# A change to a kernel

A Trainium2 kernel in raw Bass. Each change is traced through the code before it is run; then its result is given, and at the end why.

## The inputs

From the reference program:

~~~python
D_MODEL = 1024
BATCH = 1
SEQ = 512
DEPTH = 2
CHUNK = 64
N_META = 16
EPS = 1e-6
NEG = -1e30
D_FF = 2816
MIX_A = D_MODEL // 2
CONV_W = 3
B_HEADS = 8
B_KV_HEADS = 2
B_GROUP = B_HEADS // B_KV_HEADS
B_HEAD_DIM = 64
WINDOW = 128
WINDOW_CHUNKS = WINDOW // CHUNK
N_BUCKETS = 32
MAX_DIST = 128
POOL_WIDTH = D_MODEL // 2
POOL_GROUPS = 4
POOL_GROUP_DIM = POOL_WIDTH // POOL_GROUPS
POOL_WINDOWS = (2, 4, 8, 16)
M_HEADS = 4
M_HEAD_DIM = 128
M_WIDTH = M_HEADS * M_HEAD_DIM
N_EVEN = (DEPTH + 1) // 2
N_ODD = DEPTH // 2
EV_IN = 3 * MIX_A + B_HEADS * B_HEAD_DIM + 2 * B_KV_HEADS * B_HEAD_DIM
EV_CAT = MIX_A + B_HEADS * B_HEAD_DIM
OD_IN = POOL_WIDTH + 4 * M_WIDTH + 2 * M_HEADS
OD_CAT = POOL_WIDTH + M_WIDTH
kernel_name = 'hybrid_conv_swa_pool_mlstm_macaron'
_drawn_inputs = setup_inputs
def setup_inputs(seed: int = 0) -> dict:
    key = jax.random.key(seed)
    ks = jax.random.split(key, 17)
    f32 = jnp.float32
    def nrm(k, shape, s):
        return jax.random.normal(k, shape, f32) * s
    x = nrm(ks[0], (BATCH, SEQ, D_MODEL), 1.0)
    meta_tokens = nrm(ks[1], (N_META, D_MODEL), 1.0)
    rel_bias = nrm(ks[2], (N_BUCKETS, B_HEADS), 0.3)
    norm_gains = 1.0 + nrm(ks[3], (DEPTH, 3, D_MODEL), 0.02)
    final_norm = 1.0 + nrm(ks[4], (D_MODEL,), 0.02)
    ffn_w_gate = nrm(ks[5], (DEPTH, 2, D_MODEL, D_FF), D_MODEL ** -0.5)
    ffn_w_up = nrm(ks[6], (DEPTH, 2, D_MODEL, D_FF), D_MODEL ** -0.5)
    ffn_w_down = nrm(ks[7], (DEPTH, 2, D_FF, D_MODEL), D_FF ** -0.5)
    ev_w_in = nrm(ks[8], (N_EVEN, D_MODEL, EV_IN), D_MODEL ** -0.5)
    ev_conv_w = nrm(ks[9], (N_EVEN, CONV_W, MIX_A), CONV_W ** -0.5)
    ev_sinks = nrm(ks[10], (N_EVEN, B_HEADS), 0.5)
    ev_w_out = nrm(ks[11], (N_EVEN, EV_CAT, D_MODEL), EV_CAT ** -0.5)
    od_w_in = nrm(ks[12], (N_ODD, D_MODEL, OD_IN), D_MODEL ** -0.5)
    f_bias = jnp.broadcast_to(jnp.linspace(3.0, 6.0, M_HEADS, dtype=f32), (N_ODD, M_HEADS))
    od_b_gates = jnp.concatenate([jnp.zeros((N_ODD, M_HEADS), f32), f_bias], axis=-1) \
        + nrm(ks[13], (N_ODD, 2 * M_HEADS), 0.1)
    od_pool_w = nrm(ks[14], (N_ODD, POOL_GROUPS, POOL_GROUP_DIM, POOL_GROUP_DIM), POOL_GROUP_DIM ** -0.5)
    od_pool_scale = 0.5 + nrm(ks[15], (N_ODD, POOL_WIDTH), 0.05)
    od_w_out = nrm(ks[16], (N_ODD, OD_CAT, D_MODEL), OD_CAT ** -0.5)
    return {'x': x, 'meta_tokens': meta_tokens, 'rel_bias': rel_bias, 'norm_gains': norm_gains,
            'final_norm': final_norm, 'ffn_w_gate': ffn_w_gate, 'ffn_w_up': ffn_w_up, 'ffn_w_down': ffn_w_down,
            'ev_w_in': ev_w_in, 'ev_conv_w': ev_conv_w, 'ev_sinks': ev_sinks, 'ev_w_out': ev_w_out,
            'od_w_in': od_w_in, 'od_b_gates': od_b_gates, 'od_pool_w': od_pool_w,
            'od_pool_scale': od_pool_scale, 'od_w_out': od_w_out}
def setup_inputs(seed=0):
    import zlib
    import numpy as np
    out = dict(_drawn_inputs(seed))
    spreads = {}
    factors = {'final_norm': 2.871, 'ev_sinks': 8.0, 'od_pool_scale': 3.196}
    for name, (base, spread) in spreads.items():
        noise = np.random.default_rng([zlib.crc32(name.encode()), seed]).standard_normal(out[name].shape)
        drawn = base * np.exp(spread * noise) if base else spread * noise
        out[name] = __import__('jax').numpy.asarray(drawn.astype(out[name].dtype))
    for name, factor in factors.items():
        out[name] = (out[name] * factor).astype(out[name].dtype)
    return out
~~~

## The kernel

This version passes the check below. Parts that the changes do not touch are left out, as marked.

~~~python
import concourse.bass as bass
from concourse import mybir
from contextlib import ExitStack
F32 = mybir.dt.float32
F32R = mybir.dt.float32r
ALU = mybir.AluOpType
ACT = mybir.ActivationFunctionType
AX = mybir.AxisListType
P = 128
D_MODEL = 1024
D_FF = 2816
N_META = 16
SEQ = 512
L = N_META + SEQ
# ... lines 15 to 17 left out
FT = D_FF // P
HALF = L // 2
BACK = 256
FRONT = L - BACK
RING = 4
CW = 8 * P
# ... lines 24 to 26 left out
PASS_F0 = (0, 10)
PASS_F = (10, 12)
# ... lines 29 to 33 left out
B11, B12, T1, B21, B22, T3, T2, T4 = range(8)
HIGH_AT = {B11: 0, T1: 1, B22: 2, T3: 3, T2: 4, T4: 5}
# ... lines 36 to 41 left out
CHUNK, TILE, COUNT = {}, {}, {}
_n = _t = 0
for _name, _chunks, _tiles in RING_STAGES:
    CHUNK[_name], TILE[_name], COUNT[_name] = _n, _t, _chunks
    _n, _t = _n + _chunks, _t + _tiles
CHUNKS, TILES = _n, _t
GROUP, PASS_OF = {}, {}
_n = 0
for _q in range(4):
    for _p in range(2):
        _count = (PASS_F[_p] - (STD_F if (_q, _p) == (0, 0) else 0)) // 2
        GROUP[_q, _p] = (_n, _count)
        for _g in range(_n, _n + _count):
            PASS_OF[_g] = (_q, _p)
        _n += _count
def down_name(q, p):
    return f"ffn{q}" + "ab"[p]
def group_f(g):
    q, p = PASS_OF[g]
    return PASS_F0[p] + (STD_F if (q, p) == (0, 0) else 0) + 2 * (g - GROUP[q, p][0])
def raw_slot(kind, g):
# ... lines 63 to 68 stand in the diff
    return RING_FORMS.index("s1" if leads(g) and kind == "s3" else kind)
def form_slot(kind, g):
    if kind == "a11":
        return 4
    if kind == ("s1" if leads(g) else "s3"):
        return 5
    return (CHUNK[down_name(*PASS_OF[g])] + ring_place(kind, g)) % RING
RAW_COUNT, RAW_BEFORE = {}, {}
_held, _loads = {}, [0] * RING
def _placed(key, slot):
    RAW_BEFORE[key] = _held.get(slot)
    _loads[slot] += 1
    RAW_COUNT[key] = 16 * _loads[slot]
    _held[slot] = key
for _name, _chunks, _tiles in RING_STAGES:
    if _name[:3] == "ffn" and _name[4] in "ab":
        _first, _count = GROUP[int(_name[3]), "ab".index(_name[4])]
# ... lines 86 to 97 left out
def tiles_before(tile, slot=None):
    slot = acc_slot(tile) if slot is None else slot
# ... lines 100 to 105 left out
MH = 4
# ... lines 107 to 124 left out
def trunk(nc, x_dram, gains, w_gu, w_dn, ev_in, ev_out, od_in, od_out, conv_w, sinks, rel_bias, gate_b, pool_w,
          pool_scale, ident_in, onehot_in, causal_in, sel_in, out):
    table_dram = nc.dram_tensor("bias_table", [P, 8, TABLE], F32, kind="Internal").ap()
    with ExitStack() as ctx:
        def sb(name, shape, dt=F32):
            return ctx.enter_context(nc.sbuf_tensor(name, shape, dt))
# ... lines 131 to 137 stand in the diff
        wl = sb("wl", [P, 6, CW], F32R)
# ... lines 139 to 150 stand in the diff
        causal = sb("causal", [P, P])
        g_sb = sb("g_sb", [P, 7 * KT])
        ones = sb("ones", [P, P])
        ident = sb("ident", [P, P])
        rb_far = sb("rb_far", [P, 8])
        sink_sb = sb("sink_sb", [P, 8])
        conv_sb = sb("conv_sb", [P, 12])
        pools_sb = sb("pools_sb", [P, 4])
        gateb_sb = sb("gateb_sb", [P, 1])
        root_warm = sb("root_warm", [P, 16])
        eps_sb = sb("eps_sb", [P, 1])
        row = L * 4
        ff_at = (nc.sbuf_base + 31) // 32 * 32
        ff = sb("ff", [P, 8, 4, HALF])
        hs_at = (nc.sbuf_base + 31) // 32 * 32
        hs = sb("hs", [P, PASS_F[1], 2, L], F32R)
        fh_at = (nc.sbuf_base + 31) // 32 * 32
        fh = sb("fh", [P, 6, 4, HALF], F32R)
        fh_end = fh_at + 6 * 4 * HALF * 4
        fl = nc.alloc_sbuf_tensor_at("fl", [P, 8, 4, HALF], F32R, offset=ff_at)
# ... lines 171 to 233 left out
        cols = od0("cols", [P, 8, MH])
# ... lines 235 to 242 left out
        psum = ctx.enter_context(nc.psum_tensor("psum", [P, 8, 512], F32))
# ... lines 244 to 246 left out
        raw_in = [sem(f"raw_in{j}") for j in range(RING)]
        table_out, bias_in, odd_in, stored = sem("table_out"), sem("bias_in"), sem("odd_in"), sem("stored")
        ones_set = sem("ones_set")
        table_done, table_ready = sem("table_done"), sem("table_ready")
        wh_ready, wl_ready, chunk_done = sem("wh_ready"), sem("wl_ready"), sem("chunk_done")
        acc_free = sem("acc_free")
# ... lines 253 to 256 left out
        silu_ready, hh_ready, hl_ready = sem("silu_ready"), sem("hh_ready"), sem("hl_ready")
# ... lines 258 to 280 left out
        p1_done, p2_done, p3_done, p4_done = sem("p1_done"), sem("p2_done"), sem("p3_done"), sem("p4_done")
        p5_done, p6_done, p7_done = sem("p5_done"), sem("p6_done"), sem("p7_done")
        p1_copied, u_copied, p7_out, u_out = sem("p1_copied"), sem("u_copied"), sem("p7_out"), sem("u_out")
        c22_out, a_out, c21_out, b_scaled, b_up = sem("c22_out"), sem("a_out"), sem("c21_out"), sem("b_scaled"), sem("b_up")
        silu_a, silu_b, high_a, high_b = sem("silu_a"), sem("silu_b"), sem("high_a"), sem("high_b")
        xg_ready, t1_ready, t2_ready, t_ready = sem("xg_ready"), sem("t1_ready"), sem("t2_ready"), sem("t_ready")
        first_high, others_high, t1_negative = sem("first_high"), sem("others_high"), sem("t1_negative")
# ... lines 288 to 293 stand in the diff
        def halves(ap2d, real):
            return (ap2d[:, N_META:L] if real else ap2d[:, 0:L]).rearrange("p (h t) -> p h t", h=2)
        def width(real):
            return BACK if real else HALF
        def std_product(f):
            return up2 if f == STD_F - 1 else up[:, :]
        def acc(slot, real=False):
            return psum[:, 2 * slot, 0:SEQ] if real else psum[:, 2 * slot:2 * slot + 2, 0:HALF]
        def parts(slot, real=False):
            if real:
                return [(psum[:, 2 * slot, 0:SEQ], slice(N_META, L))]
            return [(psum[:, 2 * slot + j, 0:HALF], slice(HALF * j, HALF * (j + 1))) for j in range(2)]
# ... lines 306 to 308 left out
            return psum[:, 2 * slot + 1, BACK * part:BACK * (part + 1)]
        def f32(ap):
            return ap.bitcast(F32)
        def ss_part(part):
# ... lines 313 to 318 stand in the diff
            return name == "od_out" or name[:4] == "ffn3"
        def store(queue, first, count, a, b):
            dst = out[first:first + count, :, a - N_META:b - N_META].rearrange("m p t -> p m t")
            queue.dma_start(dst, x[:, first:first + count, a:b]).then_inc(stored, 16)
        @block.sync
        def _(sp):
            def freed(key):
# ... lines 326 to 328 left out
                if before in RAW_COUNT and not isinstance(before, tuple):
                    sp.wait_ge(wl_ready, before + 1)
# ... lines 331 to 334 left out
                elif kind == "a21":
                    sp.wait_ge(s3_low if leads(g) else s1_low, g + 1)
                elif kind == "a22":
                    sp.wait_ge(a22_low, g + 1)
                else:
                    sp.wait_ge(s4_sum, g + 1)
                    sp.wait_ge(p2_done, 2 * g + 2)
            def load(n, src, cols=CW):
                slot = n % RING
                freed(n)
                sp.dma_start(raw[:, slot, 0:cols], src).then_inc(raw_in[slot], 16)
            def group_loads(q, p):
                first, count = GROUP[q, p]
                for g in range(first, first + count):
                    for kind in QUARTERS:
# ... lines 350 to 353 left out
                        sp.dma_start(raw[:, slot, :].rearrange("p (s c) -> p s c", s=2),
                                     w_gu[at:at + 2, :, half:half + 512].rearrange("s p c -> p s c")).then_inc(raw_in[slot], 16)
            def down_loads(q, p, order):
                base, wide = CHUNK[down_name(q, p)], PASS_F[p] // 2
                for i, m in enumerate(order):
                    if (q, p) == (0, 0):
                        sp.wait_ge(table_kept, 1)
                        sp.dma_start(bass.AP(tensor=table_dram.tensor, offset=TABLE * i, ap=[[TABLE, 1], [8 * TABLE, P], [1, TABLE]]),
                                     sq[i:i + 1, 0:TABLE].unsqueeze(1).to_broadcast([1, P, TABLE])).then_inc(table_out, 16)
# ... lines 363 to 365 left out
            sp.dma_start(raw[:, 0, 0:CW // 2], w_gu[0, :, 0:CW // 2]).then_inc(half_in, 16)
            for m in range(KT):
                if m == 2:
                    sp.dma_start(raw[:, 0, CW // 2:CW], w_gu[0, :, CW // 2:CW]).then_inc(raw_in[0], 16)
# ... lines 370 to 388 left out
            sp.wait_ge(table_out, 16 * 8)
            sp.wait_ge(chunk_done, CHUNK["ev_in"])
# ... lines 391 to 410 left out
            sp.wait_ge(chunk_done, CHUNK["od_in"])
# ... lines 412 to 435 left out
        def _(act):
            def high(n):
                slot = n % RING
                act.wait_ge(raw_in[slot], RAW_COUNT[n])
                for (q, p), (first, count) in GROUP.items():
                    at = n - CHUNK[down_name(q, p)]
                    if 0 <= at < RING:
                        form = (p6_done, p5_done, p3_done, p4_done)[at]
# ... lines 444 to 450 stand in the diff
            warmed = [0]
            def warm(function):
                at = warmed[0]
# ... lines 454 to 456 left out
            def ring_done(kind, g):
                q, p = PASS_OF[g]
                if leads(g):
                    act.wait_ge(chunk_done, CHUNK[down_name(q, p)] - RING + ring_place(kind, g) + 1)
            def high_a11(g):
                act.wait_ge(raw_in[raw_slot("a11", g)], RAW_COUNT["a11", g])
                if g:
                    act.wait_ge(p1_done, 2 * g)
                act.activation(wh[:, 4, :], raw_quarter("a11", g), ACT.Copy).then_inc(a11_high, 1)
            def high_s3(g):
                act.wait_ge(s3_sum, g + 1)
                if leads(g):
# ... lines 469 to 471 left out
                    act.activation(wh[:, form_slot("s3", g), :], raw_quarter("a21", g), ACT.Copy).then_inc(s3_high, 1)
                else:
                    act.activation(wh[:, 5, :], ws[:, 5, :], ACT.Copy).then_inc(s3_high, 1)
            def high_s2(g):
# ... lines 476 to 479 left out
                act.activation(wh[:, form_slot("s2", g), :], raw_quarter("a11", g), ACT.Copy).then_inc(s2_high, 1)
            def high_s1(g):
                act.wait_ge(s1_sum, g + 1)
                if leads(g):
                    act.activation(wh[:, 5, :], ws[:, 5, :], ACT.Copy).then_inc(s1_high, 1)
                else:
                    act.wait_ge(p7_done if leads(g - 1) else p5_done, 2 * g)
                    act.activation(wh[:, form_slot("s1", g), :], raw_quarter("a21", g), ACT.Copy).then_inc(s1_high, 1)
            def high_s4(g):
                act.wait_ge(s4_sum, g + 1)
                act.activation(wh[:, form_slot("s4", g), :], ws[:, form_slot("s4", g), :], ACT.Copy).then_inc(s4_high, 1)
            def high_a22(g):
                ring_done("a22", g)
                act.wait_ge(raw_in[raw_slot("a22", g)], RAW_COUNT["a22", g])
# ... lines 494 to 499 stand in the diff
                at = B11 if m < 4 else B21
                act.activation(ff[:, at:at + 2, m % 4, 0:width(real)], halves(x[:, m, :], real), ACT.Copy,
                               scale=gain(v, m)).then_inc(xg_ready, 1)
            def first_forms(q, j, real):
                w = width(real)
                act.wait_ge(t1_ready, 4 * q + j + 1)
                act.activation(fh[:, 0:2, j, 0:w], ff[:, B11:T1 + 1:2, j, 0:w], ACT.Copy).then_inc(first_high, 1)
                act.activation(ff[:, T2, j, 0:w], ff[:, T1, j, 0:w], ACT.Copy, scale=-1.0).then_inc(t1_negative, 1)
            def other_forms(q, j, real):
                w = width(real)
                act.wait_ge(t_ready, 4 * q + j + 1)
                act.activation(fh[:, 2:6, j, 0:w], ff[:, B22:T4 + 1, j, 0:w], ACT.Copy).then_inc(others_high, 1)
            def square(v, i, m, real=False):
                lo = N_META if real else 0
                if v == 1 and i == 0:
                    act.wait_ge(table_out, 16 * 8)
                act.wait_ge(ss_zero, v + 1)
                act.wait_ge(ss_ready, i + KT * v)
                act.activation(sq[:, lo:L], x[:, m, lo:L], ACT.Square).then_inc(sq_ready, 1)
# ... lines 519 to 531 left out
            def p1_copy(n, real):
                g, base = n // 2, 4 * (n % 2)
                act.wait_ge(p1_done, n + 1)
                if g == GROUP[PASS_OF[g]][0]:
                    act.wait_ge(acc_free, tiles_before(TILE[down_name(*PASS_OF[g])], 2 * (n % 2) + 1))
                act.activation(psum[:, base + 2, 0:width(real)], psum[:, base, 0:width(real)], ACT.Copy).then_inc(p1_copied, 1)
            def u_copy(n, real):
# ... lines 539 to 541 left out
                act.activation(psum[:, base + 1, 0:width(real)], psum[:, base + 2, 0:width(real)], ACT.Copy).then_inc(u_copied, 1)
            def p7_copy(n, real):
                to = halves((up2 if n % 2 else gate2), real)[:, 1, :]
                act.wait_ge(p7_done, n + 1)
                act.activation(to, psum[:, 4 * (n % 2) + 3, 0:width(real)], ACT.Copy, scale=-1.0).then_inc(p7_out, 1)
            def u_negative(n, real):
                to = halves((up2 if n % 2 else gate2), real)[:, 0, :]
                act.wait_ge(p6_done, n + 1)
                act.activation(to, psum[:, 4 * (n % 2) + 2, 0:width(real)], ACT.Copy, scale=-1.0).then_inc(u_out, 1)
            def hidden_high(g, real, b):
# ... lines 552 to 556 left out
                else:
                    act.wait_ge(a_out, 2 * g + 2)
                    act.activation(hs[:, k, 0, lo:L], up[:, lo:L], ACT.Copy).then_inc(high_a, 1)
            def groups(q, p):
                real = q == 3
                lo = N_META if real else 0
                first, count = GROUP[q, p]
                end = first + count
                for g in range(first, end):
# ... lines 566 to 568 left out
                    if g == first:
                        p1_copy(2 * g + 1, real)
                        high_a22(g)
                        high_a11(g + 1)
                        if q and not p:
# ... lines 574 to 579 stand in the diff
                        high_a22(g)
                        hidden_high(g - 1, real, 1)
                    if g == first:
                        u_negative(2 * g, real)
                        if (q, p) == (0, 0):
                            act.wait_ge(hl_ready, STD_F)
# ... lines 586 to 593 left out
                        high_s3(g + 1)
                    if g > first:
                        u_copy(2 * g + 1, real)
                        act.wait_ge(hl_ready, FT * q + group_f(g))
# ... lines 598 to 603 stand in the diff
                        high_s2(g + 1)
                    act.wait_ge(a_out, 2 * g + 1)
                    act.activation(gate[:, lo:L], gate[:, lo:L], ACT.Silu).then_inc(silu_a, 1)
# ... lines 607 to 610 left out
                n = CHUNK[down_name(q, p)]
# ... lines 612 to 625 left out
            def down(q, p):
# ... lines 627 to 634 left out
                for i in range(KT):
# ... lines 636 to 641 left out
                    if not real:
                        act.wait_ge(chunk_done, n + 2 * i + 2)
                        act.wait_ge(acc_free, t + i)
# ... lines 645 to 647 left out
                    if p and (i < KT - 1 or not last):
                        act.wait_ge(acc_free, t + i + 1)
# ... lines 650 to 659 left out
                        x_gain(q + 1, i, False)
                    if g is not None and i == 4:
                        high_a11(g)
# ... lines 663 to 668 stand in the diff
                        high_s1(g)
                    if g is not None and i == 6:
                        high_s2(g)
# ... lines 672 to 674 left out
            def out_tiles(name, q):
                n, t, g, real = CHUNK[name], TILE[name], GROUP[q, 0][0], real_from(name)
                for i in range(KT):
# ... lines 678 to 681 left out
                    act.wait_ge(acc_free, t + i + 1)
# ... lines 683 to 698 left out
            act.activation(wh[:, 0, 0:CW // 2], raw[:, 0, 0:CW // 2], ACT.Copy).then_inc(half_high, 1)
            act.wait_ge(gains_in, 16)
            for m in range(KT):
                if m == 2:
                    act.wait_ge(raw_in[0], 16)
                    act.activation(wh[:, 0, CW // 2:CW], raw[:, 0, CW // 2:CW], ACT.Copy).then_inc(wh_ready, 1)
# ... lines 705 to 714 left out
            for m in range(KT):
                if m >= 2:
                    act.wait_ge(ss_ready, m - 1)
                act.activation((sq, up)[m % 2][:, :], x[:, m, :], ACT.Square).then_inc(sq_ready, 1)
            high_sum(0)
            act.activation(sq[0:8, 0:TABLE], table[:, :], ACT.Copy).then_inc(table_kept, 1)
            def std_silu(f):
                act.wait_ge(acc_free, 2 * f + 1)
                act.activation(gate[:, :], gate[:, :], ACT.Silu).then_inc(silu_ready, 1)
            def std_hidden(f):
                act.wait_ge(acc_free, 2 * f + 2)
# ... lines 726 to 903 left out
        def _(pool):
# ... lines 905 to 919 left out
            for s in range(EV_TILES):
                if s == 4:
                    pool.wait_ge(acc_free, TILE["ev_in"] + 5)
# ... lines 923 to 927 left out
                if s == 5:
                    pool.wait_ge(acc_free, TILE["ev_in"] + 6)
# ... lines 930 to 934 left out
                if s >= 7 and (s - 7) % 3 == 0:
                    j = (s - 7) // 3
                    pool.wait_ge(acc_free, TILE["ev_in"] + s + 1)
# ... lines 938 to 941 left out
            for s in range(OD_TILES):
                if s == 0:
                    pool.wait_ge(chunk_done, CHUNK["od_in"])
# ... lines 945 to 954 left out
                if OD_ORDER[s][0] == "p":
                    g = OD_ORDER[s][1]
                    w = POOL_WINDOWS[g]
                    pool.wait_ge(acc_free, TILE["od_in"] + s + 1)
# ... lines 959 to 967 left out
                    pool.tensor_tensor(d[:, N_META:L], d[:, N_META:L], pool_u[:, N_META:L],
                                       ALU.subtract).then_inc(pool_ready, 1)
# ... lines 970 to 978 left out
        def _(dve):
            steps = [0]
            def link(ins):
                steps[0] += 1
                ins.then_inc(dve_step, 1)
                dve.wait_ge(dve_step, steps[0])
# ... lines 985 to 991 stand in the diff
                beside = wh[:, slot, :].rearrange("p (k c) -> p k c", k=KT)
                source = raw[:, slot, :].rearrange("p (k c) -> p k c", k=KT)
                dve.tensor_tensor(beside[:, :, 64:100], source[:, :, 0:36], f32(beside[:, :, 0:36]),
                                  ALU.subtract).then_inc(wl_ready, 1)
            def next_low(n):
                if n + RING == CHUNK["od_in"]:
                    low_gates(n + RING)
                elif n + RING < CHUNKS:
                    low(n + RING)
            def low_a11(g):
                dve.wait_ge(a11_high, g + 1)
                dve.tensor_tensor(wl[:, 4, :], raw_quarter("a11", g), f32(wh[:, 4, :]), ALU.subtract).then_inc(a11_low, 1)
            def sum_s3(g):
                dve.wait_ge(raw_in[raw_slot("a11", g)], RAW_COUNT["a11", g])
                dve.wait_ge(raw_in[raw_slot("a21", g)], RAW_COUNT["a21", g])
                if leads(g):
                    dve.wait_ge(s1_sum, g + 1)
                    dve.tensor_tensor(raw_quarter("a21", g), raw_quarter("a11", g), raw_quarter("a21", g), ALU.add).then_inc(s3_sum, 1)
                else:
                    dve.wait_ge(p5_done if leads(g - 1) else p7_done, 2 * g)
                    dve.tensor_tensor(ws[:, 5, :], raw_quarter("a11", g), raw_quarter("a21", g), ALU.add).then_inc(s3_sum, 1)
# ... lines 1013 to 1016 left out
            def sum_s1(g):
                dve.wait_ge(raw_in[raw_slot("a21", g)], RAW_COUNT["a21", g])
                dve.wait_ge(raw_in[raw_slot("a22", g)], RAW_COUNT["a22", g])
# ... lines 1020 to 1023 left out
                dve.tensor_tensor(s1_full(g), raw_quarter("a21", g), raw_quarter("a22", g), ALU.add).then_inc(s1_sum, 1)
            def sum_s2(g):
# ... lines 1026 to 1028 left out
                dve.tensor_tensor(raw_quarter("a11", g), raw_quarter("a11", g), s1_full(g), ALU.add).then_inc(s2_sum, 1)
            def low_s3(g):
                slot = form_slot("s3", g)
                dve.wait_ge(s3_high, g + 1)
                dve.tensor_tensor(wl[:, slot, :], s3_full(g), f32(wh[:, slot, :]), ALU.subtract).then_inc(s3_low, 1)
            def low_s2(g):
                slot = form_slot("s2", g)
                dve.wait_ge(s2_high, g + 1)
                dve.tensor_tensor(wl[:, slot, :], raw_quarter("a11", g), f32(wh[:, slot, :]), ALU.subtract).then_inc(s2_low, 1)
            def low_s1(g):
# ... lines 1039 to 1041 left out
                dve.tensor_tensor(wl[:, slot, :], s1_full(g), f32(wh[:, slot, :]), ALU.subtract).then_inc(s1_low, 1)
            def sum_s4(g):
                q, p = PASS_OF[g]
                slot = form_slot("s4", g)
                if g == GROUP[q, p][0]:
                    dve.wait_ge(chunk_done, CHUNK[down_name(q, p)] - RING + 3)
                if g:
                    dve.wait_ge(p3_done, 2 * g)
                dve.wait_ge(raw_in[raw_slot("a12", g)], RAW_COUNT["a12", g])
                dve.wait_ge(s2_sum, g + 1)
                dve.tensor_tensor(ws[:, slot, :], raw_quarter("a12", g), raw_quarter("a11", g), ALU.add).then_inc(s4_sum, 1)
            def low_s4(g):
                slot = form_slot("s4", g)
                dve.wait_ge(s4_high, g + 1)
                dve.tensor_tensor(wl[:, slot, :], ws[:, slot, :], f32(wh[:, slot, :]), ALU.subtract).then_inc(s4_low, 1)
            def low_a22(g):
# ... lines 1058 to 1063 stand in the diff
                dve.tensor_tensor(ss[:, lo:L], ss[:, lo:L], sq[:, lo:L], ALU.add).then_inc(ss_ready, 1)
                dve.wait_ge(ss_ready, i + (KT * v + 1))
            def low_sum(v):
                dve.wait_ge(ss_high, SPLIT[v] + 1)
                dve.tensor_tensor(ss_part(1), ss[:, :], f32(ss_part(0)), ALU.subtract).then_inc(ss_low, 1)
            def low_x(v, m, to):
                dve.wait_ge(xh_ready, m + (KT * SPLIT[v] + 1))
                dve.scalar_tensor_tensor(out=to[:, m, 1, :], in0=x[:, m, :], scalar=gain(v, m),
                                         in1=f32(to[:, m, 0, :]), op0=ALU.mult, op1=ALU.subtract).then_inc(xl_ready, 1)
            def first_sums(q, j, real):
                w = width(real)
                dve.wait_ge(xg_ready, KT * q + ORDER.index(j) + 1)
                dve.tensor_tensor(ff[:, T1, j, 0:w], ff[:, B11, j, 0:w], ff[:, B12, j, 0:w], ALU.subtract).then_inc(t1_ready, 1)
            def first_low(q, j, real):
                w = width(real)
                dve.wait_ge(first_high, 4 * q + j + 1)
                dve.wait_ge(t1_negative, 4 * q + j + 1)
                dve.tensor_tensor(fl[:, B11:T1 + 1:2, j, 0:w], ff[:, B11:T1 + 1:2, j, 0:w], f32(fh[:, 0:2, j, 0:w]),
                                  ALU.subtract).then_inc(first_ready, 1)
            def other_sums(q, j, real):
# ... lines 1084 to 1086 left out
                dve.tensor_tensor(ff[:, T2, j, 0:w], ff[:, T2, j, 0:w], ff[:, B22, j, 0:w], ALU.subtract).then_inc(t2_ready, 1)
                dve.tensor_tensor(ff[:, T3, j, 0:w], ff[:, B22, j, 0:w], ff[:, B12, j, 0:w], ALU.subtract)
                dve.wait_ge(t2_ready, 4 * q + j + 1)
                dve.scalar_tensor_tensor(out=ff[:, T4, j, 0:w], in0=ff[:, T2, j, 0:w], scalar=-1.0, in1=ff[:, B21, j, 0:w],
                                         op0=ALU.mult, op1=ALU.subtract).then_inc(t_ready, 1)
            def other_low(q, j, real):
                w = width(real)
                dve.wait_ge(others_high, 4 * q + j + 1)
                dve.tensor_tensor(fl[:, B22:T4 + 1, j, 0:w], ff[:, B22:T4 + 1, j, 0:w], f32(fh[:, 2:6, j, 0:w]),
                                  ALU.subtract).then_inc(form_ready, 1)
# ... lines 1097 to 1138 left out
            def c22(n, real):
# ... lines 1140 to 1142 left out
                if leads(g):
# ... lines 1144 to 1148 left out
                    dve.tensor_tensor(bank, bank, u, ALU.subtract).then_inc(u_added, 1)
# ... lines 1150 to 1152 left out
                dve.tensor_tensor(to, to, psum[:, 4 * (n % 2) + 1, 0:width(real)], ALU.subtract).then_inc(c22_out, 1)
            def c21(n, real):
# ... lines 1155 to 1157 left out
                dve.tensor_tensor(to, to, psum[:, 4 * (n % 2) + 3, 0:width(real)], ALU.subtract).then_inc(c21_out, 1)
# ... lines 1159 to 1161 left out
            def up_a_out(g, real):
                dve.wait_ge(p3_done, 2 * g + 2)
                dve.wait_ge(silu_a, g + 1)
                dve.tensor_tensor(halves(up, real), rows_a(4, real), halves(gate, real), ALU.mult).then_inc(a_out, 1)
# ... lines 1166 to 1174 left out
            def hidden_low(g, real, b):
# ... lines 1176 to 1183 left out
                dve.tensor_tensor(hs[:, k, 1, lo:L], source[:, lo:L], f32(hs[:, k, 0, lo:L]), ALU.subtract).then_inc(hl_ready, 1)
            def groups(q, p):
# ... lines 1186 to 1189 left out
                for g in range(first, end):
                    if g == first:
# ... lines 1192 to 1207 left out
                        gate_b_scale(g, real)
                        continue
                    if g > first + 1:
# ... lines 1211 to 1218 stand in the diff
                    up_b_gate(g - 1, real)
                    low_s4(g)
                    hidden_low(g - 1, real, 1)
# ... lines 1222 to 1229 left out
                        sum_s2(g + 1)
                        low_s3(g + 1)
                    else:
# ... lines 1233 to 1238 stand in the diff
                hidden_low(end - 1, real, 0)
                c21(2 * end - 1, real)
                up_b_gate(end - 1, real)
# ... lines 1242 to 1244 left out
            def down(q, p):
                name = down_name(q, p)
                n = CHUNK[name]
                ring_next = (q, p) in ((0, 1), (2, 1))
                last = (q, p) == (3, 1)
                g = None if ring_next or last else GROUP[(q, 1) if p == 0 else (q + 1, 0)][0]
                order = ORDER if (q, p) == (1, 1) else range(KT)
                for i, m in enumerate(order):
# ... lines 1253 to 1258 left out
                    dve.wait_ge(acc_free, TILE[name] + i)
                    if q == 3:
                        real_residual(m, i % 4).then_inc(acc_free, 1)
                    else:
                        down_residual(m, i % 4).then_inc(acc_free, 1)
                    if ring_next or i < 6:
                        next_low(n + 2 * i + 1)
                    if ring_next:
                        v = V_FFN[q] + 1
                        low_x(v, m, xs)
# ... lines 1269 to 1278 left out
                        low_a11(g)
                    if g is not None and i == 5:
                        sum_s1(g)
                    if g is not None and i == 6:
# ... lines 1283 to 1288 stand in the diff
                        sum_s3(g)
                    if g is not None and i == 6:
                        low_s2(g)
                        low_s3(g)
                if ring_next:
                    low_sum(V_FFN[q] + 1)
            def out_tiles(name, q):
                n, t, g, v, real = CHUNK[name], TILE[name], GROUP[q, 0][0], V_FFN[q], real_from(name)
                for i, m in enumerate(ORDER):
                    dve.wait_ge(chunk_done, n + i + 1)
                    residual(m, acc_slot(t + i), real).then_inc(acc_free, 1)
# ... lines 1300 to 1320 left out
            def std_gate(f):
                dve.wait_ge(chunk_done, 2 * f + 1)
                scaled(two(gate[:, :]), 2 * f % 4).then_inc(acc_free, 1)
            def std_up(f):
                dve.wait_ge(chunk_done, 2 * f + 2)
                dve.wait_ge(silu_ready, f + 1)
                dve.tensor_tensor(two(std_product(f)), acc((2 * f + 1) % 4), two(gate[:, :]), ALU.mult).then_inc(acc_free, 1)
            def std_low(f):
                dve.wait_ge(hh_ready, f + 1)
                dve.tensor_tensor(hs[:, f, 1, :], std_product(f), f32(hs[:, f, 0, :]), ALU.subtract).then_inc(hl_ready, 1)
# ... lines 1331 to 1335 left out
            dve.tensor_tensor(wl[:, 0, 0:CW // 2], raw[:, 0, 0:CW // 2], f32(wh[:, 0, 0:CW // 2]),
                              ALU.subtract).then_inc(half_low, 1)
            dve.wait_ge(gains_in, 16)
            for m in range(KT):
                if m == 2:
                    dve.wait_ge(wh_ready, 1)
                    dve.tensor_tensor(wl[:, 0, CW // 2:CW], raw[:, 0, CW // 2:CW], f32(wh[:, 0, CW // 2:CW]),
                                      ALU.subtract).then_inc(wl_ready, 1)
# ... lines 1344 to 1346 left out
            for m in range(KT):
                dve.wait_ge(sq_ready, m + 1)
                dve.tensor_tensor(ss[:, :], ss[:, :], (sq, up)[m % 2][:, :], ALU.add).then_inc(ss_ready, 1)
# ... lines 1350 to 1672 left out
        def _(pe):
# ... lines 1674 to 1691 left out
            def from_x(n, tile, v=None, real=False, first=False, between=None, wide=False, beside=False, both=xs):
# ... lines 1693 to 1698 left out
                for k in range(KT):
                    if halved and k == KT // 2:
                        pe.wait_ge(wl_ready, 1)
# ... lines 1702 to 1717 left out
            def free(tile):
                if tiles_before(tile):
                    pe.wait_ge(acc_free, tiles_before(tile))
            def pair_sums(v, real):
                t = TILE[down_name(PASS_OF_V[v], 0)]
                pe.wait_ge(acc_free, tiles_before(t, 1))
                pe.wait_ge(acc_free, tiles_before(t, 3))
# ... lines 1725 to 1729 left out
            def product(weights, slot, s, x_form, bank, start, real, q=None):
                w = width(real)
                for j in range(4):
                    if q is not None:
                        pe.wait_ge(first_ready if x_form in (B11, T1) else form_ready, 4 * q + j + 1)
                    cols = slice(512 * s + P * j, 512 * s + P * (j + 1))
                    high_x, low_x = fh[:, HIGH_AT[x_form], j, 0:w], fl[:, x_form, j, 0:w]
                    pe.matmul(psum[:, bank, 0:w], wh[:, slot, cols], high_x, start=start and j == 0, stop=False,
                              skip_group_check=True)
                    pe.matmul(psum[:, bank, 0:w], wh[:, slot, cols], low_x, start=False, stop=False, skip_group_check=True)
                    last = pe.matmul(psum[:, bank, 0:w], wl[:, slot, cols], high_x, start=False, stop=j == 3,
                                     skip_group_check=True)
                return last
            def fresh(n, slot):
                g = n // 2
                q, p = PASS_OF[g]
                if g == GROUP[q, p][0]:
                    pe.wait_ge(acc_free, tiles_before(TILE[down_name(q, p)], slot))
# ... lines 1748 to 1751 left out
            def p1(n, real, q=None):
                s = n % 2
                pe.wait_ge(a11_low, n // 2 + 1)
                fresh(n, 2 * s)
                product(wh, 4, s, B11, 4 * s, True, real, q).then_inc(p1_done, 1)
            def p7(n, real, q=None):
                s = n % 2
                g = n // 2
                pe.wait_ge(s3_low, g + 1)
                fresh(n, 2 * s + 1)
                if leads(g) and PASS_OF[g][1] == 0 and PASS_OF[g][0]:
                    pe.wait_ge(root_ready, V_FFN[PASS_OF[g][0]] + 1)
                product(wh, form_slot("s3", n // 2), s, T3, 4 * s + 3, True, real, q).then_inc(p7_done, 1)
            def p6(n, real, q=None):
                s, g = n % 2, n // 2
                pe.wait_ge(s2_low, g + 1)
                pe.wait_ge(p1_copied, n + 1)
                product(wh, form_slot("s2", g), s, T2, 4 * s + 2, False, real, q).then_inc(p6_done, 1)
# ... lines 1770 to 1777 stand in the diff
                    last = pe.matmul(psum[:, 4 * s, 0:w], raw[:, slot, 512 * s + P * j:512 * s + P * (j + 1)],
                                     ff[:, B21, j, 0:w], start=False, stop=j == 3, skip_group_check=True)
                last.then_inc(p2_done, 1)
            def p5(n, real, q=None):
                s, g = n % 2, n // 2
                pe.wait_ge(s1_low, g + 1)
                if leads(g):
                    fresh(n, 2 * s)
                else:
                    pe.wait_ge(u_copied, n + 1 - 2 * leading(g))
                product(wh, form_slot("s1", g), s, T1, 4 * s + 1, leads(g), real, q).then_inc(p5_done, 1)
            def p3(n, real, q=None):
                s, g = n % 2, n // 2
                pe.wait_ge(s4_low, g + 1)
                pe.wait_ge(c22_out, n + 1)
                product(wh, form_slot("s4", g), s, B22, 4 * s + 1, False, real, q).then_inc(p3_done, 1)
            def p4(n, real, q=None):
                s, g = n % 2, n // 2
                pe.wait_ge(a22_low, g + 1)
                pe.wait_ge(p7_out, n + 1)
                product(wh, form_slot("a22", g), s, T4, 4 * s + 3, False, real, q).then_inc(p4_done, 1)
            def ffn(q, p):
# ... lines 1800 to 1803 left out
                for g in range(first, end):
                    n = 2 * g
                    if g == first:
                        p1(n, real, new)
                        p5(n, real, new)
                        p1(n + 1, real, new)
                        p5(n + 1, real, new)
                        p2(n, real, new)
                        p2(n + 1, real, new)
                        if q and not p:
                            pair_sums(V_FFN[q], real)
                        p6(n, real, new)
                        p6(n + 1, real, new)
                        p7(n, real, new)
                        p7(n + 1, real, new)
                        p4(n, real, new)
                        p3(n, real, new)
                        p3(n + 1, real, new)
                        p4(n + 1, real, new)
# ... lines 1823 to 1828 stand in the diff
                    if g > first + 1:
                        p4(n - 1, real)
                    p2(n, real)
                    p5(n, real)
                    p1(n + 1, real)
                    p7(n + 1, real)
                    p3(n, real)
                    p6(n + 1, real)
                    p4(n, real)
                    p2(n + 1, real)
                    p5(n + 1, real)
                base, t = CHUNK[down_name(q, p)], TILE[down_name(q, p)]
                wide = PASS_F[p] // 2
                hidden = FT * q + PASS_F0[p]
                for i in range(KT):
# ... lines 1844 to 1855 left out
                    for part in range(2):
                        n = base + 2 * i + part
                        pe.wait_ge(wl_ready, n + 1)
                        if i == 0 and part == 0:
                            pe.wait_ge(hl_ready, hidden + wide)
                        for k in range(wide * part, wide * (part + 1)):
# ... lines 1862 to 1864 left out
                            if i == 0 and part == 1 and k >= 2 * wide - 2:
                                pe.wait_ge(hl_ready, hidden + k + 1)
# ... lines 1867 to 1871 left out
                        if i == 0 and part == 0:
                            pe.wait_ge(hl_ready, hidden + 2 * wide - 2)
            def mixed(name, m, ready, real=False):
                n, t = CHUNK[name] + m, TILE[name] + m
                free(t)
                pe.wait_ge(wl_ready, n + 1)
# ... lines 1878 to 2167 left out
    data = {
        "x_t": x_t, "gains": gains, "w_gate_up": gate_up, "w_down": down, "ev_in": ev_i, "ev_out": ev_o,
        "od_in": od_i, "od_out": tiles(np.asarray(od_w_out)[0]),
        "conv_w": np.asarray(ev_conv_w)[0].reshape(3, 4, P).transpose(2, 1, 0).reshape(P, 12),
        "sinks": np.repeat(np.asarray(ev_sinks)[:, order], P, axis=0),
        "rel_bias": np.asarray(rel_bias)[:, order], "gate_b": gate_b,
# ... lines 2174 to 2187 left out
~~~

## The check

Each version is built for the chip and then run in the instruction-level simulator with its race detector on. The run must end, and the outputs must be finite and agree with the reference within bounds. A version can fail by a data race, a semaphore race, a deadlock, NaN or inf, wrong values, a read of memory that it has not written, or a refusal by the build. The simulator fills memory that was never written with NaN and refuses most reads of bytes that still belong to an earlier tile.

## Change 1, to the kernel above

~~~diff
--- before.py
+++ after.py
@@ -63,6 +63,17 @@
     return (CHUNK[down_name(*PASS_OF[g])] + QUARTERS.index(kind)) % RING
 def leads(g):
     return g == GROUP[PASS_OF[g]][0]
+def chunk_cols(n):
+    for q in range(4):
+        for p in range(2):
+            if CHUNK[down_name(q, p)] <= n < CHUNK[down_name(q, p)] + COUNT[down_name(q, p)]:
+                return PASS_F[p] // 2 * P
+    return CW
+def plain(g):
+    q, p = PASS_OF[g]
+    return p == 0 and g < GROUP[q, p][0] + 2
+def parted(g):
+    return sum(not plain(h) for h in range(g + 1))
 def leading(g):
     return sum(leads(h) for h in range(g + 1))
 def ring_place(kind, g):
@@ -131,7 +142,9 @@
         def sem(name):
             return ctx.enter_context(nc.semaphore(name))
         x = sb("x", [P, KT, L])
+        raw_at = (nc.sbuf_base + 31) // 32 * 32
         raw = sb("raw", [P, RING, CW])
+        raw_low = nc.alloc_sbuf_tensor_at("raw_low", [P, RING, CW], F32R, offset=raw_at)
         wh_at = (nc.sbuf_base + 31) // 32 * 32
         wh = sb("wh", [P, 6, CW], F32R)
         wl_at = (nc.sbuf_base + 31) // 32 * 32
@@ -139,12 +152,15 @@
         ws = nc.alloc_sbuf_tensor_at("ws", [P, 6, CW], F32, offset=wl_at)
         rms = sb("rms", [P, L])
         gate = sb("gate", [P, L])
-        up = sb("up", [P, L])
         ss = sb("ss", [P, L])
-        sq = sb("sq", [P, L])
         spare_at = (nc.sbuf_base + 31) // 32 * 32
         spare = sb("spare", [P, 3, L + 2])
         sb("spare_end", [P, 8])
+        sq_at = (nc.sbuf_base + 31) // 32 * 32
+        sq = sb("sq", [P, L])
+        up = sb("up", [P, L])
+        high_12 = nc.alloc_sbuf_tensor_at("high_12", [P, CW], F32R, offset=spare_at + (8 * (L + 2) + 31) // 32 * 32)
+        first_12 = nc.alloc_sbuf_tensor_at("first_12", [P, CW], F32R, offset=sq_at)
         ss_parts = nc.alloc_sbuf_tensor_at("ss_parts", [P, 2, L], F32R, offset=spare_at + (4 * (L + 2) + 31) // 32 * 32)
         gate2, up2 = spare[:, 0, 2:2 + L], spare[:, 1, 0:L]
         ones_r = sb("ones_r", [P, P], F32R)
@@ -288,6 +304,7 @@
         form_ready, first_ready, u_added = sem("form_ready"), sem("first_ready"), sem("u_added")
         down_front, down_back, down_scaled = sem("down_front"), sem("down_back"), sem("down_scaled")
         table_kept = sem("table_kept")
+        a12_split, b21_split = sem("a12_split"), sem("b21_split")
         block = ctx.enter_context(nc.Block())
         def two(ap2d, real=False):
             return ap2d[:, N_META:L] if real else ap2d.rearrange("p (a b) -> p a b", a=2)
@@ -313,6 +330,8 @@
             return ss_parts[:, part, :]
         def gain(v, m):
             return g_sb[:, bass.ds(KT * v + m, 1)]
+        def a12_in(g):
+            return first_12 if leads(g) else high_12
         def raw_quarter(kind, g):
             return raw[:, raw_slot(kind, g), :]
         def real_from(name):
@@ -444,7 +463,8 @@
                         act.wait_ge(form, 2 * (first + count))
                 if n >= RING:
                     act.wait_ge(chunk_done, n - RING + 1)
-                act.activation(wh[:, slot, :], raw[:, slot, :], ACT.Copy).then_inc(wh_ready, 1)
+                w = chunk_cols(n)
+                act.activation(wh[:, slot, 0:w], raw[:, slot, 0:w], ACT.Copy).then_inc(wh_ready, 1)
             def next_high(n):
                 if n + RING < CHUNKS:
                     high(n + RING)
@@ -494,6 +514,21 @@
                 if g:
                     act.wait_ge(p4_done, 2 * g)
                 act.activation(wh[:, form_slot("a22", g), :], raw_quarter("a22", g), ACT.Copy).then_inc(a22_high, 1)
+            def high_a12(g):
+                q, p = PASS_OF[g]
+                act.wait_ge(raw_in[raw_slot("a12", g)], RAW_COUNT["a12", g])
+                act.wait_ge(p2_done, 2 * g)
+                if leads(g):
+                    act.wait_ge(hl_ready, FT * q + PASS_F0[p])
+                    if q == 0:
+                        act.wait_ge(table_out, 16 * 8)
+                else:
+                    act.wait_ge(acc_free, TILE[down_name(q, p)])
+                act.activation(a12_in(g)[:, :], raw_quarter("a12", g), ACT.Copy).then_inc(a12_split, 1)
+            def high_b21(q, real):
+                w = width(real)
+                act.wait_ge(t_ready, 4 * q + 4)
+                act.activation(fl[:, B12, :, 0:w], ff[:, B21, :, 0:w], ACT.Copy).then_inc(b21_split, 1)
             def split_x(v, m, to):
                 act.activation(to[:, m, 0, :], x[:, m, :], ACT.Copy, scale=gain(v, m)).then_inc(xh_ready, 1)
             def gained(v, m, real):
@@ -574,6 +609,8 @@
                             pair_root(V_FFN[q], real)
                             warm(ACT.Silu)
                     if g > first:
+                        if not plain(g):
+                            high_a12(g)
                         hidden_high(g - 1, real, 0)
                         u_copy(2 * g, real)
                         high_s4(g)
@@ -598,6 +635,8 @@
                     p7_copy(2 * g + 1, real)
                     if g > first:
                         u_negative(2 * g + 1, real)
+                    if q and not p and g == first + 1:
+                        high_b21(q, real)
                     if g + 1 == end:
                         high(CHUNK[down_name(q, p)])
                     if g == first:
@@ -663,6 +702,10 @@
                     if g is not None and i == 7:
                         p1_copy(2 * g, real)
                         high_s4(g)
+                        if not p:
+                            high_a12(g)
+                    if (q, p) == (0, 0) and i == 1:
+                        high_b21(0, False)
                     if x_next:
                         x_high(q + 1, i, False)
                     if g is not None and i == 5:
@@ -985,7 +1028,8 @@
             def low(n):
                 slot = n % RING
                 dve.wait_ge(wh_ready, n + 1)
-                dve.tensor_tensor(wl[:, slot, :], raw[:, slot, :], f32(wh[:, slot, :]), ALU.subtract).then_inc(wl_ready, 1)
+                w = chunk_cols(n)
+                dve.tensor_tensor(wl[:, slot, 0:w], raw[:, slot, 0:w], f32(wh[:, slot, 0:w]), ALU.subtract).then_inc(wl_ready, 1)
             def low_gates(n):
                 slot = n % RING
                 dve.wait_ge(wh_ready, n + 1)
@@ -1058,6 +1102,15 @@
                 slot = form_slot("a22", g)
                 dve.wait_ge(a22_high, g + 1)
                 dve.tensor_tensor(wl[:, slot, :], raw_quarter("a22", g), f32(wh[:, slot, :]), ALU.subtract).then_inc(a22_low, 1)
+            def low_a12(g):
+                dve.wait_ge(a12_split, 2 * parted(g) - 1)
+                dve.tensor_tensor(raw_low[:, raw_slot("a12", g), :], raw_quarter("a12", g), f32(a12_in(g)[:, :]),
+                                  ALU.subtract).then_inc(a12_split, 1)
+            def low_b21(q, real):
+                w = width(real)
+                dve.wait_ge(b21_split, 2 * q + 1)
+                dve.wait_ge(p2_done, 2 * GROUP[q, 0][0] + 4)
+                dve.tensor_tensor(fl[:, B21, :, 0:w], ff[:, B21, :, 0:w], f32(fl[:, B12, :, 0:w]), ALU.subtract).then_inc(b21_split, 1)
             def add_square(v, i, real=False):
                 lo = N_META if real else 0
                 dve.wait_ge(sq_ready, i + (KT * v + 1))
@@ -1211,8 +1264,13 @@
                         c22(2 * g - 1, real)
                     low_s2(g)
                     low_s1(g)
-                    up_a_out(g - 1, real)
+                    if g == first + 1:
+                        up_a_out(g - 1, real)
                     sum_s4(g)
+                    if not plain(g):
+                        low_a12(g)
+                    if g > first + 1:
+                        up_a_out(g - 1, real)
                     hidden_low(g - 1, real, 0)
                     if g > first + 1:
                         c21(2 * g - 1, real)
@@ -1233,6 +1291,8 @@
                         low(n)
                     c21(2 * g, real)
                     gate_b_scale(g, real)
+                    if q and not p and g == first + 1:
+                        low_b21(q, real)
                 c22(2 * end - 1, real)
                 low(n + 1)
                 up_a_out(end - 1, real)
@@ -1283,6 +1343,10 @@
                         low_s1(g)
                     if g is not None and i == 7:
                         low_s4(g)
+                        if not p:
+                            low_a12(g)
+                    if (q, p) == (0, 0) and i == 2:
+                        low_b21(0, False)
                     if x_next:
                         x_low(q + 1, i, False)
                     if g is not None and i == 5:
@@ -1770,8 +1834,20 @@
             def p2(n, real, q=None):
                 s, g = n % 2, n // 2
                 w, slot = width(real), raw_slot("a12", g)
+                pe.wait_ge(p1_copied, n + 1)
+                if not plain(g):
+                    pe.wait_ge(b21_split, 2 * PASS_OF[g][0] + 2)
+                    pe.wait_ge(a12_split, 2 * parted(g))
+                    for j in range(4):
+                        cols = slice(512 * s + P * j, 512 * s + P * (j + 1))
+                        high_x, low_x = fl[:, B12, j, 0:w], fl[:, B21, j, 0:w]
+                        pe.matmul(psum[:, 4 * s, 0:w], a12_in(g)[:, cols], high_x, start=False, stop=False, skip_group_check=True)
+                        pe.matmul(psum[:, 4 * s, 0:w], a12_in(g)[:, cols], low_x, start=False, stop=False, skip_group_check=True)
+                        last = pe.matmul(psum[:, 4 * s, 0:w], raw_low[:, slot, cols], high_x, start=False, stop=j == 3,
+                                         skip_group_check=True)
+                    last.then_inc(p2_done, 1)
+                    return
                 pe.wait_ge(raw_in[slot], RAW_COUNT["a12", g])
-                pe.wait_ge(p1_copied, n + 1)
                 for j in range(4):
                     if q is not None:
                         pe.wait_ge(xg_ready, KT * q + ORDER.index(4 + j) + 1)
@@ -1823,6 +1899,18 @@
                         continue
                     p1(n, real)
                     p7(n, real)
+                    if p and g == first + 1:
+                        p6(n, real)
+                        p5(n, real)
+                        p1(n + 1, real)
+                        p7(n + 1, real)
+                        p2(n, real)
+                        p3(n, real)
+                        p6(n + 1, real)
+                        p4(n, real)
+                        p2(n + 1, real)
+                        p5(n + 1, real)
+                        continue
                     if g > first + 1:
                         p3(n - 1, real)
                     p6(n, real)
~~~

### Trace

1. The hunks, in order.
- Helpers `chunk_cols`, `plain`, `parted`.
- `raw_low` aliases `raw`. `sq` and `up` move behind `spare_end`. `high_12` lies at `spare_at + 4256`, and `first_12` at `sq_at`.
- Semaphores `a12_split`, `b21_split`; selector `a12_in`.
- `high`/`low` are narrowed to `chunk_cols(n)`.
- ACT `high_a12`, `high_b21`, called in `groups` and `down`.
- DVE `low_a12`, `low_b21`; `up_a_out(g-1)` goes behind `low_a12` when `g > first + 1`.
- PE `p2` gets a three-matmul F32R branch into bank 4s, and p=1, `g == first + 1` gets a new product order.

2. Addresses. L = 528, so one `spare` row is 530*4 = 2120 bytes and three are 6360. `spare_end` ends near 6400, where `sq` begins. `sq` is 2112 bytes (66*32), so `up` follows directly at 8512. `high_12` takes 4256..8352: `spare` row 2, `spare_end`, and 1952 bytes of `sq`. `up2` ends at 2120 + 2112 = 4232, below 4256, and `up` is not reached. `first_12` is 4096 bytes from `sq_at`, all of `sq` and 1984 of the 2112 bytes of `up`. No tensor grows. `ss_parts` spans 2144..6368 and does overlap `high_12`.

3. Is `ss_parts` live under `high_12`? `high_12` serves groups that neither lead nor are plain: p=0 from first+2, p=1 from first+1. For q > 0 PE's `pair_sums` in the leading group reads `ss` itself, not `ss_parts`. ACT's `pair_root` is in that same group, earlier in ACT's queue. The next squares are in `down(q, 1)`, which follows on PE after the last `p2`, and ACT waits on `chunk_done` there. This closes for the printed users. Other aliases (lines 171 to 233) are left out.

4. Is `up` live under `first_12`? Only p=1 leaders use it, since p=0 leaders are plain. `act.wait_ge(hl_ready, FT * q + PASS_F0[p])` is 22q + 10, so every hidden tile of p=0 that lay in `up` has been read out of it. The next printed write of `up` is `up_a_out(g-1)` in group first+1, behind `dve.wait_ge(p3_done, 2 * g + 2)`. PE issues both leading `p2` calls before the leading `p3` calls, and the skill's TensorE page says that matmuls complete in program order. Closed.

5. Is the table in `sq` safe? The DMAs read `sq[i:i+1, 0:TABLE]` during `down_loads(0, 0)`. The first non-plain group is the leader of (0,1), and `high_a12` waits `table_out` >= 128 there. SP issues all eight table DMAs in that loop, before the next group's quarters, so the wait is satisfiable. Later `high_12` writes follow on the same ACT queue.

6. How many groups has (0,0)? The count is (10 - STD_F)/2, and the line setting STD_F is left out. Three groups would put a non-plain `p2` ahead of `high_b21(0)`, which is only in `down(0,0)`. One group would leave `p2_done >= 4` unreachable in `low_b21(0)`. The change fits exactly two; its value cannot be read from the printed lines. With two, groups 0 and 1 are plain and `p2_done = 4` is already due when PE enters `down(0,0)`.

7. `a12_split` counts. For the k-th non-plain group ACT makes 2k-1, DVE waits 2k-1 and makes 2k, PE waits 2k. Can ACT's next increment stand in for DVE's? `high_a12(g)` waits `p2_done >= 2g`, that is both halves of g-1, and those waited for 2*parted(g-1). For k=1, 1 then 2; for k=2 ACT adds only after 2 was reached. Across plain groups PE order keeps the same bound. No ambiguous increment. The same wait protects `high_12` and `first_12` from overwrite under PE reads.

8. `b21_split` counts. At q it goes 2q to 2q+1 (ACT), then 2q+2 (DVE), and PE waits 2q+2. The next ACT increment follows `t_ready >= 4(q+1)+4`, produced later on DVE's queue. Ordered.

9. B21 storage. Is B12 still needed when `high_b21` overwrites it? Readers of B12 are T1 and T3. The T3 subtraction stands before the T4 instruction carrying `t_ready`, and ACT waits 4q+4. `first_low` writes slots 0 and 2 only, and `other_low` slots 4 to 7, so 1 and 3 are free for the pair. Does `low_b21` overwrite B21 under a plain fp32 read? It waits `p2_done >= 2*first + 4`, covering groups first and first+1. T4, another reader, precedes `t_ready`, and the read by `high_b21` is covered by the wait for `b21_split` >= 2q+1. For q=3 both use width 256, as does `p2`.

10. The raw slot. `low_a12` writes over a12 in place. Readers are `high_a12` (counted by 2k-1) and `sum_s4`. In groups `sum_s4(g)` stands directly before it. For a leader, `low_s4` before it waits `s4_high`, which follows `s4_sum`. `high_a12` itself waits `raw_in`. SP's refill waits `s4_sum` and `p2_done >= 2g+2`, and `p2` waits for the low half. So the refill is not early, nor for a leader the write; in groups only program order stands between `sum_s4(g)` and the write.

11. Deadlock in a middle trip, g > first+1. ACT does `high_s1(g)`, `p1_copy(2g)` and then `high_a12(g)`, which waits for p2(2g-1) in PE's previous iteration. Ahead of it there are p3(2g-2), p6(2g-1) and p4(2g-2), fed by ACT and DVE work of iteration g-1. DVE then does `low_s2`, `low_s1`, `sum_s4` (p3(2g-1), which PE issues before p6(2g) and p2(2g)), `low_a12`, and `up_a_out(g-1)`. PE p2(2g) needs `low_a12`, `p1_copied` and `b21_split`, but not `up_a_out(g-1)`. p5(2g) needs `u_copy`, behind `hidden_high(g-1)`, behind `up_a_out(g-1)`. No printed edge returns to p2. The count `a_out` keeps its sequence.

12. The new order at p=1, first+1: p1(n), p7(n), p6(n), p5(n), p1(n+1), p7(n+1), p2(n), p3(n). Bank 4 must be clear of the leader before p1(n+1). Its reader is `up_a_out(g-1)`, which for `g == first + 1` stays before `sum_s4` and `low_a12`, so it needs nothing from p2(n). p5(n) needs `u_copy`, behind `high_a12(g)`, which waits only on leader products. Could p5_done be taken for p2 done? `c22` reads bank 4s+1, while `p2` writes 4s; `up_a_out` waits for p3, still after p2. `high_s1` of the next group uses p5 of n+1, still last. The bank waits in lines 1748 to 1751 are left out, but they concern the previous n.

13. The leading p=1 group. ACT at i=7 does `p1_copy`, `high_s4`, `high_a12`. PE reaches p1 before p2, so the copy is not blocked by the new wait. DVE's `low_a12` follows `low_s4`.

14. `low_b21` for q > 0 stands after `gate_b_scale(g)` and waits for p2(n+1) of a plain group. That product needs only a raw quarter and `p1_copied`. Its PE predecessors take forms already lowered. (q,0) has five groups, so group first+2 exists.

15. Operands. Weights and moving data in the branch are all F32R, written by ACT Copy or DVE subtract under F32R names. `start=False` continues bank 4s from `p1`. High*high, high*low and low*high match `product`, so the dropped term is low*low. With p=0, `chunk_cols` is 5*128 = 640, and with p=1 it is 768; each part consumes exactly `wide` k-tiles, so the skipped columns are not read. `CHUNK[down_name]` holds two chunks per output tile, consistent with `base + 2*i + part`.

16. Weighing. The riskiest access is `first_12` over `sq` and `up`; it closes by the `hl_ready`, `table_out` and `p3_done` waits. What remains is the hidden STD_F and hidden users of the moved buffers. No printed line gives a fault, so a pass is forecast.

Verdict before the run: it passes the check (chance of passing: 79 in 100).

### Result

The version passed the check. It also gave the right result on a Trainium2 chip.

## Why change 1 passed

A near version read memory that it had not written, or went out of bounds:

~~~text
RuntimeError: Attempt to read data for sbuf tensor raw (id: 7) accessed memory that's potentially conflicting with
  - raw_low_49 (line 141, 
~~~

From that version to this one:

~~~diff
--- before.py
+++ after.py
@@ -64,4 +64,10 @@
 def leads(g):
     return g == GROUP[PASS_OF[g]][0]
+def chunk_cols(n):
+    for q in range(4):
+        for p in range(2):
+            if CHUNK[down_name(q, p)] <= n < CHUNK[down_name(q, p)] + COUNT[down_name(q, p)]:
+                return PASS_F[p] // 2 * P
+    return CW
 def plain(g):
     q, p = PASS_OF[g]
@@ -458,5 +464,6 @@
                 if n >= RING:
                     act.wait_ge(chunk_done, n - RING + 1)
-                act.activation(wh[:, slot, :], raw[:, slot, :], ACT.Copy).then_inc(wh_ready, 1)
+                w = chunk_cols(n)
+                act.activation(wh[:, slot, 0:w], raw[:, slot, 0:w], ACT.Copy).then_inc(wh_ready, 1)
             def next_high(n):
                 if n + RING < CHUNKS:
@@ -1022,5 +1029,6 @@
                 slot = n % RING
                 dve.wait_ge(wh_ready, n + 1)
-                dve.tensor_tensor(wl[:, slot, :], raw[:, slot, :], f32(wh[:, slot, :]), ALU.subtract).then_inc(wl_ready, 1)
+                w = chunk_cols(n)
+                dve.tensor_tensor(wl[:, slot, 0:w], raw[:, slot, 0:w], f32(wh[:, slot, 0:w]), ALU.subtract).then_inc(wl_ready, 1)
             def low_gates(n):
                 slot = n % RING
~~~

The place most easily broken is the tail of a `raw` ring slot. `low_a12` writes all 1024 columns of the a12 slot under the name `raw_low`. A down chunk that later takes that slot needs only `PASS_F[p] // 2 * P` columns: 10 // 2 * 128 = 640, or 12 // 2 * 128 = 768. The load likely fills just those (`load(n, src, cols=CW)` takes a width, but the call in `down_loads` is left out), so the last 384 or 256 columns stay `raw_low` bytes.

In the near version `high` and `low` read `raw[:, slot, :]` in full. Its message says that a read of `raw` conflicts with `raw_low_49`. It does not name the reading instruction; it is likely `high`, which comes first. Only the widths differ between the two versions, and `raw[:, slot, 0:w]` keeps both readers inside the fresh columns.

The kernel before the change also read the full width, but no `raw_low` existed: the tail held old quarter data written as `raw`. The rule, that the simulator refuses most reads of bytes last written under another tensor's name, comes from the check and the message. The down products use `wide` tiles of 128 columns per part, so the stale tail likely never entered a result. The near version on a chip: not run.

The trace in hindsight. Step 15 came nearest: 640 and 768 recount correctly, and "the skipped columns are not read" is the property the narrowing needs. Step 12 is loose in one phrase: `high_a12(g)` does not wait "only on leader products", since it also waits for `raw_in` and, for a group that does not lead, for `acc_free` to reach `TILE[down_name(q, p)]`. These waits concern a load and the tiles before this down pass, so they do not change its conclusion. The gap is step 10, which follows `low_a12` to the refill of the slot but never asks who reads the tail under the name `raw` after a narrow down load; the narrowing was therefore treated as harmless, not as required. The result settles the doubts about STD_F in step 6, the unseen aliases in step 3 and the hidden bank waits in step 12, as far as the check and the chip run reach. Those steps rested partly on left-out lines.

To carry over. When a change writes a ring slot through an alias of another name, check every later read of the slot under the first name against the columns that the refill really writes, unused tails included.
